# A change to a kernel

A Trainium2 kernel in raw Bass. Each change is traced through the code before it is run; then its result is given, and at the end why.

## The inputs

From the reference program:

~~~python
D_MODEL = 1024
BATCH = 1
SEQ = 1024
DEPTH = 1
CHUNK = 64
EPS = 1e-6
SB_HEADS = 8
SB_HEAD_DIM = 64
SB_WIDTH = SB_HEADS * SB_HEAD_DIM
SB_BLOCK = 128
DN_HEADS = 4
DN_HEAD_DIM = 128
DN_WIDTH = DN_HEADS * DN_HEAD_DIM
CONV_WIDTH = 4
DN_CHUNK = CHUNK
ADA_SCALE = 0.3
IN_SIZES = [SB_WIDTH] * 4 + [DN_WIDTH] * 4 + [DN_HEADS] * 2 + [D_MODEL] * 2
IN_COLS = sum(IN_SIZES)
IN_SPLITS = [int(s) for s in np.cumsum(IN_SIZES)[:-1]]
kernel_name = "hybrid_stickbreak_gated_deltanet_block"
_drawn_inputs = setup_inputs
def setup_inputs(seed: int = 0) -> dict:
    key = jax.random.key(seed)
    ks = jax.random.split(key, 16)
    f32 = jnp.float32
    D = D_MODEL
    nrm = lambda k, shape, s: jax.random.normal(k, shape, f32) * s
    dt = jnp.exp(jax.random.uniform(ks[10], (DEPTH, DN_HEADS), f32, math.log(1e-3), math.log(1e-1)))
    return {
        "x": nrm(ks[0], (BATCH, SEQ, D), 1.0),
        "c": nrm(ks[1], (BATCH, D), 1.0),
        "ada_w": nrm(ks[2], (DEPTH, D, 3 * D), ADA_SCALE * D ** -0.5),
        "ada_b": nrm(ks[3], (DEPTH, 3 * D), 0.02),
        "norm_g": 1.0 + nrm(ks[4], (DEPTH, D), 0.02),
        "w_in": nrm(ks[5], (DEPTH, D, IN_COLS), D ** -0.5),
        "sb_q_g": 1.0 + nrm(ks[6], (DEPTH, SB_HEAD_DIM), 0.02),
        "sb_k_g": 1.0 + nrm(ks[7], (DEPTH, SB_HEAD_DIM), 0.02),
        "conv_w": nrm(ks[8], (DEPTH, CONV_WIDTH, 3 * DN_WIDTH), CONV_WIDTH ** -0.5),
        "dn_a_log": jnp.log(jax.random.uniform(ks[9], (DEPTH, DN_HEADS), f32, 1.0, 16.0)),
        "dn_dt_bias": dt + jnp.log(-jnp.expm1(-dt)),
        "dn_norm_g": 1.0 + nrm(ks[11], (DEPTH, DN_HEAD_DIM), 0.02),
        "w_branch_sb": nrm(ks[12], (DEPTH, SB_WIDTH, D), SB_WIDTH ** -0.5),
        "w_branch_dn": nrm(ks[13], (DEPTH, DN_WIDTH, D), DN_WIDTH ** -0.5),
        "w_out": nrm(ks[14], (DEPTH, D, D), D ** -0.5),
    }
def setup_inputs(seed=0):
    import zlib
    import numpy as np
    out = dict(_drawn_inputs(seed))
    spreads = {}
    factors = {'ada_b': 6.337,
     'norm_g': 8.0,
     'sb_q_g': 8.0,
     'sb_k_g': 8.0,
     'dn_a_log': 6.049,
     'dn_dt_bias': 2.745,
     'dn_norm_g': 8.0}
    for name, (base, spread) in spreads.items():
        noise = np.random.default_rng([zlib.crc32(name.encode()), seed]).standard_normal(out[name].shape)
        drawn = base * np.exp(spread * noise) if base else spread * noise
        out[name] = __import__('jax').numpy.asarray(drawn.astype(out[name].dtype))
    for name, factor in factors.items():
        out[name] = (out[name] * factor).astype(out[name].dtype)
    return out
~~~

## The kernel

This version passes the check below. Parts that the changes do not touch are left out, as marked.

~~~python
from contextlib import ExitStack
import numpy as np
import concourse.bass as bass
from concourse import mybir
F32 = mybir.dt.float32
F32R = mybir.dt.float32r
ALU = mybir.AluOpType
ACT = mybir.ActivationFunctionType
X = mybir.AxisListType.X
P = 128
EPS = 1e-6
MASKED = -(2.0 ** 100)
# ... lines 13 to 28 left out
def hybrid_block(nc, x, c, ada_w, ada_b, norm_g, w_in, sb_q_g, sb_k_g, conv_w, dn_a_log, dn_dt_bias,
                 dn_norm_g, w_branch_sb, w_branch_dn, w_out, const, out, upto=99):
    _, S, D = x.shape
    ST, KT = S // P, D // P
    SBW, DNW = w_branch_sb.shape[1], w_branch_dn.shape[1]
    HD = sb_q_g.shape[1]
    SBH = SBW // HD
# ... lines 36 to 38 left out
    assert (S, D, HD, DND, TAPS) == (1024, 1024, 64, 128, 4) and SBW == DNW == 512
# ... lines 40 to 49 left out
    with ctx:
# ... lines 51 to 97 left out
        r.at = over_h.at
# ... lines 99 to 109 left out
        gain = r("gain", [P, 3, HD])
# ... lines 111 to 114 left out
        qk = r("qk", [P, 2, 3, 2, S], F32R)
# ... lines 116 to 171 left out
        after = high("after", [P, P], F32R)
# ... lines 173 to 216 left out
        def cast(ap):
            return ap.bitcast(F32)
# ... lines 219 to 295 left out
        def pe_0(pe):
# ... lines 297 to 299 left out
            for _ in range(WARM):
# ... lines 301 to 315 left out
        def halves_of(kt):
            return (slice(0, S),) if kt else (slice(0, 512), slice(512, S))
# ... lines 318 to 338 left out
        def act_0(act):
# ... lines 340 to 355 left out
            def keep_turned(half, kt):
                act.wait_ge(xt_mm, KT * half + kt + 1)
                nc.scalar.copy(hturn[:, kt, 512 * half:512 * half + 512], turned(half, kt)).then_inc(xt_ok, 1)
            def high_w(q):
                act.wait_ge((const_in, w1_in[0], w1_in[1], w1_in[1])[q], 32 if q else 64)
                kts = slice(2 * q, 2 * q + 2)
                nc.scalar.copy(w1hi[:, :, kts, 0:256], w1raw[:, :, kts, 0:256]).then_inc(w1q_hi if q < 2 else w1_hi, 1)
# ... lines 363 to 369 left out
            def modulate(kt):
# ... lines 371 to 379 left out
                for cols in halves_of(kt):
                    for h in (hst[:, kt % 2], hhi[:, kt]):
                        t = nc.scalar.activation(h[:, cols], hturn[:, kt, cols], ACT.Identity, bias=shift[:, kt:kt + 1],
# ... lines 383 to 408 left out
        def dve_0(dve):
# ... lines 410 to 425 left out
            def low_h(kt):
                for i, cols in enumerate(halves_of(kt)):
                    dve.wait_ge(hf_ok, kt + 2 if kt else i + 1)
                    nc.vector.tensor_tensor(hlo[:, kt, cols], hst[:, kt % 2, cols], cast(hhi[:, kt, cols]),
                                            ALU.subtract).then_inc(hlo_ok, 1)
            def low_w(q):
                dve.wait_ge(w1q_hi if q < 2 else w1_hi, q % 2 + 1)
                kts = slice(2 * q, 2 * q + 2)
                nc.vector.tensor_tensor(w1lo[:, :, kts, 0:256], w1raw[:, :, kts, 0:256], cast(w1hi[:, :, kts, 0:256]),
                                        ALU.subtract).then_inc(w1q_lo if q < 2 else w1_lo, 1)
# ... lines 436 to 485 left out
        def low_1(pool, ch):
# ... lines 487 to 489 left out
            nc.gpsimd.tensor_tensor(low_of(ch)[:, :, 0:n], w1raw[:, ch % 2, :, 0:n], cast(high_of(ch)[:, :, 0:n]),
                                    ALU.subtract).then_inc(w1_lo, 1)
        def low_2(dve):
            dve.wait_ge(w1_hi, 3)
            nc.vector.tensor_tensor(w1lo2, w1raw[:, 0, :, 0:256], cast(w1hi2), ALU.subtract).then_inc(w1_lo, 1)
# ... lines 495 to 500 left out
        def sp_1(sp):
            sp.dma_start(gain[:, 0], sb_q_g.to_broadcast([P, HD])).then_inc(par1_in, 16)
            sp.dma_start(gain[:, 1], sb_k_g.to_broadcast([P, HD])).then_inc(par1_in, 16)
# ... lines 504 to 523 left out
        def half_v(i):
            return slice(256 * i, 256 * i + 256)
# ... lines 526 to 569 left out
                pe.wait_ge(w1_lo, ch + 1)
                for st in range(ST):
                    n = (ch - 1) * ST + st
                    pe.wait_ge(r_ok, n - 2 if ch == 2 and st < 4 else n - 3)
                    for kt in range(KT):
                        h_hi, h_lo = (h[:, kt, P * st:P * st + P] for h in (hhi, hlo))
                        if ch == NCH - 1:
                            t = three(bank(n % 4)[:, 0:width_1(ch)], h_hi, h_lo, high_of(ch)[:, kt, 0:width_1(ch)],
                                      low_of(ch)[:, kt, 0:width_1(ch)], kt == 0, kt == KT - 1)
                            continue
                        nc.tensor.matmul(bank(n % 4), h_hi, both_of(ch)[:, :, kt], start=kt == 0, stop=False,
                                         skip_group_check=True)
                        t = nc.tensor.matmul(bank(n % 4)[:, 0:256], h_lo, high_of(ch)[:, kt, 0:256], start=False,
                                             stop=kt == KT - 1, skip_group_check=True)
                    t.then_inc(r_mm, 1)
        def act_1(act):
            for st in range(ST):
                act.wait_ge(r_mm, st + 1)
                t = (st + 2) % FIRST if st < FIRST else st
                nc.scalar.copy(rows[:, 0, t, :], bank(t)).then_inc(r_ok, 1)
            for n in range(ST, (NCH - 1) * ST):
                ch, st = n // ST + 1, n % ST
                if ch == NCH - 1 and st == 0:
                    act.wait_ge(gate_mm, 1)
                    nc.scalar.copy(gate[:], psum[:, 5:7, :].rearrange("p a b -> p (a b)"))
                act.wait_ge(r_mm, n + 1)
                if ch == NCH - 1:
                    nc.scalar.copy(ba[:, st, :], bank(n % 4)[:, 256:256 + WB])
                    act.wait_ge(join_ok, n - 2 * ST + 1)
                    nc.scalar.copy(rows[:, 2, st, 256:512], bank(n % 4)[:, 0:256]).then_inc(r_ok, 1)
                else:
                    if ch == 4:
                        act.wait_ge(join_ok, n - 2 * ST + 1)
                    nc.scalar.copy(rows[:, 1 if ch == 2 else 2, st], bank(n % 4)).then_inc(r_ok, 1)
                if n in (2 * ST + 7, 4 * ST + 1):
                    act.wait_ge(ss1_ok, 1 if n < 4 * ST else 2)
                    link(act, act_chain, nc.scalar.activation(y1[:], ss1[:], ACT.Ln, bias=eps_ap[:, 0:1], scale=1.0 / HD))
                    nc.scalar.activation(y1[:], y1[:], ACT.Exp, scale=-0.5).then_inc(y1_ok, 1)
                    if n >= 4 * ST:
                        act.preload_act_table_set("sigmoid_and_others")
        def dve_1(dve):
            def gate_sum(g):
                dve.wait_ge(adag_in[g % 2], 16 * (g // 2 + 1))
                weighted_sum(dve, gacc[:, P * g:P * g + P], adag[:, g % 2], gate_part)
            def squares(part):
                for st in range(ST):
                    t = nc.vector.tensor_tensor(sq1[:, st % 2], rows[:, part, st], rows[:, part, st], ALU.mult)
                    link(dve, dve_chain, t)
                    t = nc.vector.tensor_reduce(ss1[:, SBH * st:SBH * (st + 1)],
                                                sq1[:, st % 2].rearrange("p (h d) -> p h d", d=HD), X, ALU.add)
                t.then_inc(ss1_ok, 1)
            def normalize(part):
                dve.wait_ge(y1_ok, part + 1)
                link(dve, dve_chain, newton(dve, ss1[:], 1.0 / HD, EPS, y1[:], (nt1[:, 0], nt1[:, 1]),
                                            rstd1[:].rearrange("p s h -> p (s h)")))
                for st in range(ST):
                    v = rows[:, part, st].rearrange("p (h d) -> p h d", d=HD)
                    t = nc.vector.tensor_tensor(v, v, rstd1[:, st, :, None].to_broadcast([P, SBH, HD]), ALU.mult)
                    if part:
                        link(dve, dve_chain, t)
                        t = nc.vector.tensor_tensor(v, v, gain[:, 2, None, :].to_broadcast([P, SBH, HD]), ALU.mult)
                if part:
                    t.then_inc(n1_ok, 1)
            high_1(dve, 2)
            low_2(dve)
            high_1(dve, 3)
            dve.wait_ge(par1_in, 64)
            nc.vector.scalar_tensor_tensor(out=gain[:, 2], in0=gain[:, 0], scalar=float(HD) ** -0.5, in1=gain[:, 1],
                                           op0=ALU.mult, op1=ALU.mult)
            for g in range(GG // 2):
                gate_sum(g)
            high_1(dve, 4)
            for g in range(GG // 2, GG):
                gate_sum(g)
            dve.wait_ge(par1_in, 80)
            dve.wait_ge(gate_part, GG)
            nc.vector.tensor_tensor(gacc[0:1, :], gacc[0:1, :], adab[0:1, :], ALU.add).then_inc(gacc_ok, 1)
            dve.wait_ge(r_ok, ST)
            squares(0)
            normalize(0)
# ... lines 650 to 658 stand in the diff
                    pool.wait_ge(join_ok, (ch - 2) * ST)
                for st in range(ST):
                    pool.wait_ge(r_ok, (ch - 1) * ST + st + 1)
                    both = rows[:, 1 if ch == 2 else 2, st]
                    nc.gpsimd.tensor_tensor(rows[:, ch // 2, st, 256 * (ch % 2):256 * (ch % 2) + 256],
                                            both[:, 0:256], both[:, 256:512], ALU.add).then_inc(join_ok, 1)
            low_1(pool, 3)
            join(2)
            low_1(pool, 4)
            join(3)
            low_1(pool, 5)
            join(4)
            pool.wait_ge(r_mm, (NCH - 2) * ST)
            split_lo(pool, 0)
        NF = 2 * ZT + 2 * KT
        F2 = 2
        wbs_v = w_branch_sb[0].rearrange("(t p) n -> p t n", p=P)
        wbd_v = w_branch_dn[0].rearrange("(t p) n -> p t n", p=P)
        columns = [COL_SBZ + P * i for i in range(ZT)] + [COL_DNZ + P * i for i in range(ZT)]
        for i in range(KT):
            columns += [COL_MSB + P * i, COL_MDN + P * i]
        columns[F2:F2] = [COL_DN + P * i for i in range(CT)]
        tiles = [[(0, KT, w_v[:, :, n:n + P])] for n in columns]
        for i in range(KT):
            tiles.append([(0, ZT, wbs_v[:, :, P * i:P * i + P]), (ZT, KT, wbd_v[:, :, P * i:P * i + P])])
        w3_in, w3_hi, w3_lo = sem("w3_in"), sem("w3_hi"), sem("w3_lo")
        T3, T4, T6 = F2, F2 + CT, CT + NF
        loaded = [16 * sum(len(parts) for parts in tiles[:i + 1]) for i in range(len(tiles))]
        (br_mm, sg_ok, tg_ok, yt_ok) = (sem("m_" + n) for n in ("br_mm", "sg_ok", "tg_ok", "yt_ok"))
        d_mm, z_mm4 = sem("d_mm"), sem("z_mm4")
        def used(eng, i):
            if T3 <= i < T4:
                eng.wait_ge(d_mm, 2 * (i - T3 + 1))
            elif i < T6:
                eng.wait_ge(z_mm4, 2 * ((i if i < T3 else i - CT) + 1))
            else:
                eng.wait_ge(br_mm, 2 * (i - T6) + 2)
        def weights(i):
            return tuple(w3x) if i == 1 else (w3hi[:, i % 2], w3lo[:, i % 2])
        def load_w3(sp, i):
            if i >= 1:
                sp.wait_ge(w3_lo, i)
            for a, b, src in tiles[i]:
                sp.dma_start(w3raw[:, a:b], src).then_inc(w3_in, 16)
        def split_hi(dve, i):
            dve.wait_ge(w3_in, loaded[i])
            if i >= 2:
                used(dve, i - 2)
            nc.vector.tensor_copy(weights(i)[0], w3raw[:]).then_inc(w3_hi, 1)
        def split_lo(pool, i):
            pool.wait_ge(w3_hi, i + 1)
            if i >= 2:
                used(pool, i - 2)
            hi, lo = weights(i)
            nc.gpsimd.tensor_tensor(lo, w3raw[:], cast(hi), ALU.subtract).then_inc(w3_lo, 1)
        def have_w3(pe, i):
            pe.wait_ge(w3_hi, i + 1)
            pe.wait_ge(w3_lo, i + 1)
        def project(out_, i, half, k0=0, k1=KT, moving=(hhi, hlo), ends=(True, True)):
            hi, lo = weights(i)
            for kt in range(k0, k1):
                for m, (a, b) in enumerate(((hi, 0), (hi, 1), (lo, 0))):
                    t = nc.tensor.matmul(out_, a[:, kt, :], moving[b][:, kt, 512 * half:512 * half + 512],
                                         start=(ends[0] and kt == k0 and m == 0),
                                         stop=(ends[1] and kt == k1 - 1 and m == 2))
            return t
        zc_ok = sem("zc_ok")
        z_out = [sem(f"z_out{i}") for i in range(2)]
        PRE, MID, HOP, SOLVE, BACK, LEVEL, SCAN, TAIL = 3, 6, 32, 36, 40, 12, 11, 8
        AT_MID = PRE * ST
        AT_HOP = AT_MID + MID * ST
        AT_SOLVE = AT_HOP + HOP
        AT_BACK = AT_SOLVE + SOLVE
        AT_LEVEL = AT_BACK + BACK
        AT_SCAN = AT_LEVEL + LEVEL
        AT_TAIL = AT_SCAN + SCAN * ST
        BEFORE = 16
        PIECES = 2 * KT
        NPIECES = NF * PIECES
        AFTER = (F2 * PIECES + BEFORE + AT_TAIL + TAIL) // KT
# ... lines 739 to 750 left out
                pe.wait_ge(zc_ok, n // KT - 1)
            t = project(fill_bank(n // KT), i, half, kt, kt + 1, ends=(kt == 0, kt == KT - 1))
            if kt == KT - 1:
                t.then_inc(z_mm4, 1)
        def store_z(act, m, staged):
            act.wait_ge(zc_ok, m + 1)
            half = z_dram[m // 2, :, 512 * (m % 2):512 * (m % 2) + 512].rearrange("p (a b) -> p a b", b=P)
            act.dma_start(half, staged).then_inc(z_out[m % 2], 16)
        FILL_BANK = 6
        fill_at = {-1: 8, 0: 8, 65: 2}
        fill_at.update({17 + 3 * j: 1 for j in range(PIECES - 2)})
        def fill_2(pe, step):
            done = sum(k for at, k in fill_at.items() if at < step)
            for n in range(done, done + fill_at.get(step, 0)):
                i, half, kt = n // PIECES, n // KT % 2, n % KT
                if n % PIECES == 0:
                    have_w3(pe, i)
                if kt == 0 and n:
                    pe.wait_ge(zc_ok, n // KT)
                t = project(bank(FILL_BANK), i, half, kt, kt + 1, ends=(kt == 0, kt == KT - 1))
                if kt == KT - 1:
                    t.then_inc(z_mm4, 1)
        def copy_fill_2(act, step):
            done = sum(k for at, k in fill_at.items() if at <= step)
            if fill_at.get(step, 0) and done % KT == 0:
                m = done // KT - 1
                act.wait_ge(z_mm4, m + 1)
                if m >= 1:
                    act.wait_ge(z_out[(m - 1) % 2], 16 * ((m + 1) // 2))
                nc.scalar.copy(zst2, bank(FILL_BANK).rearrange("p (a b) -> p a b", b=P)).then_inc(zc_ok, 1)
                store_z(act, m, zst2)
        def copy_z(act, n):
            if n % KT == KT - 1:
                act.wait_ge(z_mm4, n // KT + 1)
                if n // KT >= 2:
                    act.wait_ge(z_out[n // KT % 2], 16 * (n // KT // 2))
                nc.scalar.copy(zst[:, n // KT % 2], fill_bank(n // KT)).then_inc(zc_ok, 1)
                store_z(act, n // KT, zst[:, n // KT % 2].rearrange("p (a b) -> p a b", b=P))
            if n % PIECES == 11 and n // PIECES != AFTER // 2 and fill_tile(n) + 2 <= T6:
                load_w3(act, fill_tile(n) + 2)
        def next_hi(dve, n):
            if n % PIECES == 3:
                split_hi(dve, fill_tile(n) + 1)
        def next_lo(pool, n):
            if n % PIECES == 4:
                split_lo(pool, fill_tile(n) + 1)
        steps = [(pair, qb, head) for pair in range(PAIRS) for qb in range(ST - 1, -1, -1) for head in range(2)]
        NST = len(steps)
        PER = 2 * ST
        def keys(n):
            return P * (steps[n][1] + 1)
        def chunks(n):
            return range(steps[n][1] // 4 + 1)
        tile_of, first_tile = {}, []
        for n in range(NST):
            first_tile.append(len(tile_of))
            for a in chunks(n):
                tile_of[n, a] = len(tile_of)
        first_tile.append(len(tile_of))
        groups = [[ST * pair + i for i in some] for pair in range(PAIRS) for some in ((0,), (1,), (2,), (3,), (4, 5), (6, 7))]
        group_of = {m: j for j, ms in enumerate(groups) for m in ms}
        ending = {ms[-1]: j for j, ms in enumerate(groups)}
        reader = {t: group_of[n // 2] for (n, a), t in tile_of.items()}
        TURNS = ((1, 0), (1, 1), (0, 1), (0, 0))
        def turn_at(n):
            k = n % PER - ST
            return 4 * (n // PER + 1) + k if 0 <= k < 4 and n // PER + 1 < PAIRS else None
        (c2_in, c2_ok, e_in, dv_ok, ve_mm, ve_ok, z_mm, keep_ok, scan_ok, q_mm, fh_ok, fl_ok, dup_ok, t_mm, w_ok,
         v_mm, o_ok) = (sem("a_" + n) for n in (
             "c2_in", "c2_ok", "e_in", "dv_ok", "ve_mm", "ve_ok", "z_mm", "keep_ok", "scan_ok", "q_mm", "fh_ok",
             "fl_ok", "dup_ok", "t_mm", "w_ok", "v_mm", "o_ok"))
        o_out = [sem(f"a_o_out{i}") for i in range(2)]
        def z_cols(n):
            return psum[:, 2 * (n % 2):2 * (n % 2) + 2, :].rearrange("p a b -> p (a b)")[:, 0:keys(n)]
        def turn_bank(u):
            return bank((4, 5, 0, 7)[u] if u < 4 else 1 + 2 * (u % 2))
        def t_cols(n, a):
            return bank(4 + tile_of[n, a] % 2)[:, 0:min(512, keys(n) - 512 * a)]
        def o_cols(m):
            return bank(7)[:, P * (m % 2):P * (m % 2) + P]
# ... lines 831 to 842 stand in the diff
            sp.wait_ge(vd_out, 48)
            sp.dma_start(vE[:], v_dram[1:1 + S].rearrange("(t p) n -> t p n", p=P)[:, P - 1]).then_inc(e_in, 16)
            load_shifted(sp, 1)
            load_w3(sp, 1)
            for n in range(NST + 5):
                if n == 2 * PER:
                    load_w3(sp, 2)
                if n == 3 * PER + ST:
# ... lines 851 to 857 stand in the diff
                        sp.wait_ge(o_ok, m + 1)
                        sp.dma_start(o_dram[pair, :, P * qb:P * qb + P], ost[:, m % 2]).then_inc(o_out[m % 2], 16)
            for b in range(2):
                sp.wait_ge(o_out[b], 16 * NST // 4)
                sp.wait_ge(z_out[b], 16 * F2)
        def pe_2(pe):
            def turn(u):
                part, half = TURNS[u % 4]
                if u >= 4:
                    pe.wait_ge(fl_ok, u - 1)
                elif u == 2:
                    pe.wait_ge(r_ok, (NCH - 1) * ST)
                for j in range(4):
                    f = turn_r(turn_bank(u)[:, P * j:P * j + P],
                               rowsr[:, part, 4 * half + j, P * (u // 4):P * (u // 4) + P])
                f.then_inc(q_mm, 1)
            def scores(n):
                pair, qb, head = steps[n]
                if n == PER:
                    pe.wait_ge(c2_ok, 3)
# ... lines 878 to 883 stand in the diff
                    pe.wait_ge(keep_ok, n - 1)
                q, k_hi, k_lo = (qk[:, pair % 2, i, head] for i in range(3))
                for c0 in range(0, keys(n), 512):
                    c1 = min(c0 + 512, keys(n))
                    z = bank(2 * (n % 2) + c0 // 512)
                    nc.tensor.matmul(z[:, 0:c1 - c0], q[:, P * qb:P * qb + P], k_hi[:, c0:c1], start=True,
                                     stop=False, skip_group_check=True)
                    m = nc.tensor.matmul(z[:, 0:c1 - c0], q[:, P * qb:P * qb + P], k_lo[:, c0:c1], start=False,
                                         stop=True, skip_group_check=True)
                m.then_inc(z_mm, 1)
            def flips(n):
                pe.wait_ge(scan_ok, n + 1)
                for a in chunks(n):
                    t = tile_of[n, a]
                    if t >= 2:
                        pe.wait_ge(w_ok, t - 1)
                    for kb_ in range(4 * a, min(4 * a + 4, steps[n][1] + 1)):
                        f = turn_r(t_cols(n, a)[:, P * (kb_ - 4 * a):P * (kb_ - 4 * a) + P],
                                   stickr[:, n % NC, P * kb_:P * kb_ + P])
                    f.then_inc(t_mm, 1)
            def values(j):
                last = groups[j][-1]
                pair = steps[2 * last][0]
                pe.wait_ge(w_ok, first_tile[2 * last + 2])
                pe.wait_ge(dv_ok, pair + 1)
                pe.wait_ge(ve_ok, 1)
                if groups[j][0]:
                    pe.wait_ge(o_ok, groups[j][0])
                for m in groups[j]:
                    qb = steps[2 * m][1]
                    for kb_ in range(qb + 1):
                        for head in range(2):
                            h0 = HD * head
                            v = nc.tensor.matmul(o_cols(m)[h0:h0 + HD],
                                                 rows[:, 2, kb_, P * pair + h0:P * pair + h0 + HD],
                                                 wT_slots[tile_of[2 * m + head, kb_ // 4] % NW][:, kb_ % 4],
                                                 start=kb_ == 0, stop=kb_ == qb, skip_group_check=True)
                v.then_inc(v_mm, 1)
            pe.wait_ge(n1_ok, 1)
            pe.wait_ge(r_ok, (NCH - 2) * ST + 1)
            for u in range(4):
                turn(u)
            fill_2(pe, -1)
            pe.wait_ge(c2_ok, 1)
            scores(0)
            scores(1)
            for n in range(NST + 5):
                if n == 2:
                    pe.wait_ge(e_in, 16)
                    for pair in range(PAIRS):
                        t = nc.tensor.transpose(bank(7)[:, ST * pair:ST * pair + ST], vE[:, P * pair:P * pair + P],
                                                ident[0:ST, 0:ST])
                    t.then_inc(ve_mm, 1)
                if n + 2 < NST:
                    scores(n + 2)
                fill_2(pe, n)
                if turn_at(n) is not None:
                    turn(turn_at(n))
                if n >= 4 and n % 2 == 0 and (n - 4) // 2 in ending:
                    values(ending[(n - 4) // 2])
                if 1 <= n <= NST:
                    flips(n - 1)
        def act_2(act):
            def high(u):
                pp, part, cols = half_of(u)
# ... lines 949 to 954 stand in the diff
            def keep(n):
                act.wait_ge(z_mm, n + 1)
                if n >= NC:
                    act.wait_ge(t_mm, first_tile[n - NC + 1])
                nc.scalar.activation(stick[:, n % NC, 0:keys(n)], z_cols(n), ACT.Sigmoid, scale=-1.0).then_inc(keep_ok, 1)
            def copy_w(n, a):
                t = tile_of[n, a]
                act.wait_ge(t_mm, t + 1)
                if t >= NW:
                    act.wait_ge(v_mm, reader[t - NW] + 1)
                w = min(512, keys(n) - 512 * a)
                nc.scalar.copy(wT_slots[t % NW][:, 0:w // P], t_cols(n, a).rearrange("p (a b) -> p a b", b=P)).then_inc(w_ok, 1)
            def copy_out(m):
                pair, qb, _ = steps[2 * m]
                act.wait_ge(v_mm, group_of[m] + 1)
                if m == 0:
                    act.wait_ge(ve_ok, 1)
                if m >= 2:
                    act.wait_ge(o_out[m % 2], 16 * (m // 2))
                nc.scalar.activation(ost[:, m % 2], o_cols(m), ACT.Identity,
                                     bias=vTe[:, pair, qb:qb + 1]).then_inc(o_ok, 1)
            for u in range(4):
                high(u)
            copy_fill_2(act, -1)
            keep(0)
            keep(1)
            for n in range(NST + 6):
                if n >= 5 and n % 2 and (n - 5) // 2 in ending:
                    for m in groups[ending[(n - 5) // 2]]:
                        copy_out(m)
                if n + 2 < NST:
                    keep(n + 2)
                if turn_at(n) is not None:
                    high(turn_at(n))
                if 1 <= n <= NST:
                    for a in chunks(n - 1):
                        copy_w(n - 1, a)
                copy_fill_2(act, n)
        def dve_2(dve):
# ... lines 994 to 999 stand in the diff
                                                cast(qk[0:HD, pp, part, head, cols]), ALU.subtract)
                t.then_inc(fl_ok, 1)
            def scan(n):
                dve.wait_ge(keep_ok, n + 1)
                p_ = stick[:, n % NC, 0:keys(n)][:, ::-1]
                nc.vector.tensor_tensor_scan(p_, p_, floor[:, S - keys(n):S][:, ::-1], 1.0, ALU.mult,
                                             ALU.max).then_inc(scan_ok, 1)
            for u in range(4):
                low(u)
            dve.wait_ge(c2_in, 16)
            dve.wait_ge(c2_ok, 2)
            scan(0)
            for n in range(1, NST + 1):
                if n < NST:
                    scan(n)
                if n == 2:
                    dve.wait_ge(ve_mm, 1)
                    nc.vector.tensor_copy(vTe[:].rearrange("p a b -> p (a b)"), bank(7)[:, 0:PAIRS * ST]).then_inc(ve_ok, 1)
                if turn_at(n - 1) is not None:
                    low(turn_at(n - 1))
                if n in (13, 2 * PER + 13):
                    split_hi(dve, 1 if n == 13 else 2)
            split_hi(dve, T3 + 1)
        def pool_2(pool):
            nc.gpsimd.memset(cast(qk[HD:P, 0, 2]), 0.0).then_inc(c2_ok, 1)
            pool.wait_ge(c2_ok, 1)
            nc.gpsimd.memset(floor[:, 0:S - P], 0.0).then_inc(c2_ok, 1)
            pool.wait_ge(c2_ok, 2)
            for pair in range(PAIRS):
                if pair % 2 == 0:
                    pool.wait_ge(v_in[pair // 2], 16)
                v = rows[:, 2, :, P * pair:P * pair + P]
                nc.gpsimd.tensor_tensor(v, vsh[pair // 2][:, :, P * (pair % 2):P * (pair % 2) + P], v,
                                        ALU.subtract).then_inc(dv_ok, 1)
# ... lines 1034 to 1041 stand in the diff
                 "QS qe Y xs xr SU S AV o so oy on OT aOT pre const bias cum e4 state")
        g = {n: sem("g_" + n) for n in names.split()}
        (pad_ok, tap_ok, cv_ok) = (sem("d_" + n) for n in ("pad_ok", "tap_ok", "cv_ok"))
        pre_a, pre_b = sem("pre_a"), sem("pre_b")
        def decays_exp(act):
            act.wait_ge(pre_a, 1)
            nc.scalar.activation(expa[:], alog[:], ACT.Exp)
            nc.scalar.activation(tmpa[:, 0], tmpa[:, 0], ACT.Exp, scale=-1.0)
            link(act, act_chain, nc.scalar.activation(ldec[:], ldec[:], ACT.Exp))
            nc.scalar.activation(ldec[:], ldec[:], ACT.Ln, bias=1.0).then_inc(pre_b, 1)
        def decays_in(dve):
            ch = lambda ins: link(dve, dve_chain, ins)
            b_in, a_in = ba[:, :, 0:DNH], ba[:, :, DNH:2 * DNH]
            t0, t1 = tmpa[:, 0], tmpa[:, 1]
            ch(nc.vector.tensor_scalar(t0, b_in, -80.0, None, ALU.max))
            ch(nc.vector.tensor_tensor(t1, a_in, dtb[:, None, :].to_broadcast([P, ST, DNH]), ALU.add))
            nc.vector.tensor_scalar(ldec[:], t1, EXP_MAX, None, ALU.min).then_inc(pre_a, 1)
            dve.wait_ge(pre_b, 1)
            ch(nc.vector.tensor_tensor(t1, t1, ldec[:], ALU.max))
            ch(nc.vector.tensor_scalar(t0, t0, 1.0, None, ALU.add))
            ch(nc.vector.reciprocal(beta[:], t0))
            ch(nc.vector.scalar_tensor_tensor(out=ldec[:], in0=t1, scalar=-1.0,
                                              in1=expa[:, None, :].to_broadcast([P, ST, DNH]), op0=ALU.mult,
                                              op1=ALU.mult))
            ch(nc.vector.tensor_copy(ldec_hi[:], ldec[:]))
            nc.vector.tensor_tensor(ldec_lo[:], ldec[:], cast(ldec_hi[:]), ALU.subtract)
            dve.drain().then_inc(g["pre"], 1)
        def pe_3(pe):
            for i in range(CT):
                have_w3(pe, T3 + i)
                for half in range(2):
                    n = 2 * i + half
                    if n >= 4:
                        pe.wait_ge(pad_ok, n - 3)
                    project(bank(n % 4), T3 + i, half).then_inc(d_mm, 1)
            pe.wait_ge(g["pre"], 1)
            pe.wait_ge(g["const"], 16)
            for j, m in enumerate((c4raw[:, 1], c4raw[:, 2], ones[:])):
                t = nc.tensor.matmul(bank(7)[:, 32 * j:32 * j + 32], m, ldec[:].rearrange("p s h -> p (s h)"),
                                     start=True, stop=True)
            t.then_inc(g["cum"], 1)
        def act_3(act):
            decays_exp(act)
            for i in range(CT + 1):
                if i < CT:
                    for half in range(2):
                        n = 2 * i + half
                        act.wait_ge(d_mm, n + 1)
                        if i == 0 and half == 0:
                            act.wait_ge(tap_ok, 1)
                        if i >= 2 and half == 0:
                            act.wait_ge(tap_ok, 1 + TAPS * (i - 1))
                        nc.scalar.copy(xpad[:, i % 2, TAPS - 1 + 512 * half:TAPS - 1 + 512 * half + 512],
                                       bank(n % 4)).then_inc(pad_ok, 1)
                if i >= 1:
                    act.wait_ge(tap_ok, 1 + TAPS * i)
                    nc.scalar.activation(dnT[:, i - 1, :], cacc[:, (i - 1) % 2], ACT.Silu).then_inc(cv_ok, 1)
        def dve_3(dve):
            nc.vector.memset(xpad[:, :, 0:TAPS - 1], 0.0).then_inc(tap_ok, 1)
            decays_in(dve)
            for i in range(CT):
                if i >= 1:
                    split_hi(dve, T3 + i + 1)
                dve.wait_ge(pad_ok, 2 * i + 2)
                if i == 0:
                    dve.wait_ge(tap_ok, 1)
                if i >= 2:
                    dve.wait_ge(cv_ok, i - 1)
                acc = cacc[:, i % 2]
                tap = [paramT[:, V_CW + CT * k + i:V_CW + CT * k + i + 1] for k in range(TAPS)]
                nc.vector.tensor_scalar(acc, xpad[:, i % 2, 0:S], tap[0], None, ALU.mult).then_inc(tap_ok, 1)
                for k in range(1, TAPS):
                    dve.wait_ge(tap_ok, 1 + TAPS * i + k)
                    nc.vector.scalar_tensor_tensor(out=acc, in0=xpad[:, i % 2, k:k + S], scalar=tap[k], in1=acc,
                                                   op0=ALU.mult, op1=ALU.add).then_inc(tap_ok, 1)
        def pool_3(pool):
            for i in range(2, CT + 1):
                split_lo(pool, T3 + i)
        def flat(t):
            return t.rearrange("p h d -> p (h d)")
# ... lines 1122 to 1127 left out
        def sp_4(sp):
            def to_blocks(half):
                sp.wait_ge(g["AT"], ST // 2 * (half + 1))
                n = slice(NB // 2 * half, NB // 2 * (half + 1))
# ... lines 1132 to 1141 left out
            def inverses_in():
                sp.wait_ge(g["iout"], 32)
                for b in range(4):
                    part = slice(32 * b, 32 * b + 32)
# ... lines 1146 to 1164 left out
        def band(b):
            return slice(32 * b, 32 * b + 32)
# ... lines 1167 to 1352 left out
        def act_4(act):
# ... lines 1354 to 1372 left out
            def copy_below_32(q):
                act.wait_ge(g["T32"], q + 1)
                for a in (1, 3):
                    t = nc.scalar.copy(T32[band(a), NB // 2 * q:NB // 2 * (q + 1)].rearrange("p n i -> p (n i)"),
                                       bank(4 + q)[band(a)])
                t.then_inc(g["c32"], 1)
            def copy_turn_64(e):
# ... lines 1380 to 1382 left out
                nc.scalar.copy(X64[:].rearrange("p n i -> p (n i)"), bank(4)[0:64]).then_inc(g["x64"], 1)
            def copy_below_64(e):
# ... lines 1385 to 1387 left out
                nc.scalar.copy(T64[64:P].rearrange("p n i -> p (n i)"), bank(5)[64:P]).then_inc(g["c64"], 1)
            def copy_keys(r):
# ... lines 1390 to 1392 left out
                nc.scalar.copy(flat(kr[:, r % 2]), bank(5)).then_inc(g["kc"], 1)
# ... lines 1394 to 1413 left out
            def copy_out_t(r):
                act.wait_ge(g["OT"], r + 1)
                nc.scalar.copy(dnT[:, 0:DNH, P * r:P * r + P], by_head(bank(r % 2))).then_inc(g["aOT"], 1)
# ... lines 1417 to 1548 left out
                    nc.vector.tensor_tensor(v, v, along(fo[:, 0, r]), ALU.mult).then_inc(g["on"], 1)
# ... lines 1550 to 1599 left out
        def pool_4(pool):
# ... lines 1601 to 1603 left out
            def log_decays(r):
                if r >= 1:
                    pool.wait_ge(g["D"], r)
                for m, part in enumerate((cast(ldec_hi[:, r]), ldec_lo[:, r])):
# ... lines 1608 to 1627 left out
        def load_gating(sp, step):
# ... lines 1629 to 1648 left out
            if ZT + 1 <= step < ZT + 3:
                kts = slice(KT // 2 * (step - ZT - 1), KT // 2 * (step - ZT))
# ... lines 1651 to 1654 left out
        def high_part(act, i):
            act.wait_ge(g_ok, i + 1)
            nc.scalar.copy(ohi[:, i, :], zraw[:, i, :]).then_inc(ohi_ok, 1)
# ... lines 1658 to 1684 left out
        def dve_5(dve):
            def low_part(i):
                dve.wait_ge(ohi_ok, i + 1)
                nc.vector.tensor_tensor(olo[:, i, :], zraw[:, i, :], cast(ohi[:, i, :]), ALU.subtract).then_inc(olo_ok, 1)
# ... lines 1689 to 1743 left out
        def rows_of(half):
            return slice(512 * half, 512 * half + 512)
# ... lines 1746 to 1759 left out
        def pool_6(pool):
            def low(n):
                pool.wait_ge(y_hi, n + 1)
                nc.gpsimd.tensor_tensor(hlo[:, n // 2, rows_of(n % 2)], sg[:, n // 2 % 2, 0, rows_of(n % 2)],
                                        cast(hhi[:, n // 2, rows_of(n % 2)]), ALU.subtract).then_inc(y_lo, 1)
# ... lines 1765 to 1772 left out
        def split_w7(dve, n):
            half, kts = n // 2, slice(KT // 2 * (n % 2), KT // 2 * (n % 2 + 1))
# ... lines 1775 to 1778 left out
            nc.vector.tensor_tensor(w7lo[half][:, kts], raw, cast(w7hi[half][:, kts]), ALU.subtract).then_inc(w7_lo, 1)
        def sp_7(sp):
            sp.wait_ge(br_mm, 2 * KT)
            for n in range(2 * ST + 4):
# ... lines 1783 to 1786 left out
                if n in (1, 2):
                    kts = slice(KT // 2 * (n - 1), KT // 2 * n)
# ... lines 1789 to 1826 left out
        def _(sp):
# ... lines 1828 to 1847 left out
        def _(pe):
            run(pe, pe_0, pe_1, pe_2, pe_3, pe_4, pe_6, pe_7)
        @block.scalar
        def _(act):
            run(act, act_0, act_1, act_2, act_3, act_4, act_5, act_6)
        @block.vector
        def _(dve):
            run(dve, dve_0, dve_1, dve_2, dve_3, dve_4, dve_5, dve_6, dve_7)
        @block.gpsimd
        def _(pool):
# ... lines 1858 to 1871 left out
~~~

## The check

Each version is built for the chip and then run in the instruction-level simulator with its race detector on. The run must end, and the outputs must be finite and agree with the reference within bounds. A version can fail by a data race, a semaphore race, a deadlock, NaN or inf, wrong values, a read of memory that it has not written, or a refusal by the build. The simulator fills memory that was never written with NaN and refuses most reads of bytes that still belong to an earlier tile. The race detector takes semaphore waits and drains, with what follows from them, as order. Queue order serves between TensorE's matmuls and transposes, except in the row-tile case below; on another engine it does not order a compute instruction's write after an earlier compute instruction's read, whatever the distance. It also counts as data races, when nothing orders them, two engines on one PSUM bank and 32-partition quadrant, reads included; two matmuls from different row tiles of one tiling mode into one bank and quadrant; and two Pool instructions in which different Q7 cores both read or both write the same 16 partitions, the cores being counted from each operand's start partition. A wait on an engine's compute instruction covers its earlier compute instructions. Most reads of SBUF or PSUM bytes last written under another tensor's name are refused, padding included.

## Change 1, to the kernel above

~~~diff
--- before.py
+++ after.py
@@ -650,9 +650,9 @@
             high_1(dve, 5)
             dve.wait_ge(join_ok, 2 * ST)
             squares(1)
+            normalize(1)
             dve.wait_ge(r_mm, (NCH - 2) * ST)
             split_hi(dve, 0)
-            normalize(1)
         def pool_1(pool):
             def join(ch):
                 if ch > 2:
@@ -831,12 +831,26 @@
         def half_of(u):
             part, half = TURNS[u % 4]
             return u // 4 % 2, part, slice(512 * half, 512 * half + 512)
+        def wide(u):
+            return u >= 4 and half_of(u)[1] == 1
+        def heads_in(u):
+            return 16 + 48 * (2 * (u // 4 - 1) + u % 4 + 1)
         def sp_2(sp):
             sp.dma_start(floor[:, S - P:S], const_v[:, 6]).then_inc(c2_in, 16)
             def second_half(u):
                 pp, _, cols = half_of(u)
                 sp.wait_ge(fh_ok, u + 1)
                 sp.dma_start(cast(qk[HD:P, pp, 1, :, cols]), cast(qk[0:HD, pp, 1, :, cols])).then_inc(dup_ok, 16)
+            def part_heads(u):
+                pp, _, cols = half_of(u)
+                k_hi, k_lo = (cast(qk[:, pp, i, :, cols]) for i in (1, 2))
+                sp.wait_ge(fh_ok, u + 1)
+                for rows_ in (slice(0, HD), slice(HD, P)):
+                    sp.dma_start(k_hi[rows_, 1], k_hi[HD:P, 0]).then_inc(c2_in, 16)
+                sp.wait_ge(fl_ok, u + 1)
+                sp.dma_start(k_lo[0:HD, 1], k_lo[HD:P, 0]).then_inc(c2_in, 16)
+                sp.wait_ge(c2_in, heads_in(u))
+                sp.dma_start(k_hi[HD:P, 0], k_hi[0:HD, 0]).then_inc(dup_ok, 16)
             for u in range(2):
                 second_half(u)
             store_v(sp, 1)
@@ -851,7 +865,7 @@
                     load_w3(sp, T3 + 1)
                 u = turn_at(n)
                 if u is not None and u % 4 < 2:
-                    second_half(u)
+                    part_heads(u)
                 if n >= 5 and n % 2 and (n - 5) // 2 in ending:
                     for m in groups[ending[(n - 5) // 2]]:
                         pair, qb, _ = steps[2 * m]
@@ -878,6 +892,8 @@
                 if n % PER == 0:
                     pe.wait_ge(fl_ok, 4 * pair + 3)
                     pe.wait_ge(dup_ok, 32 * (pair + 1))
+                    if pair:
+                        pe.wait_ge(c2_ok, 3 + 2 * pair)
                 if n % PER == 1:
                     pe.wait_ge(fl_ok, 4 * pair + 4)
                 if n >= 2:
@@ -949,6 +965,9 @@
                 act.wait_ge(q_mm, u + 1)
                 if u == 4:
                     act.wait_ge(dv_ok, PAIRS)
+                if wide(u):
+                    nc.scalar.copy(qk[:, pp, 1, 0, cols], turn_bank(u)).then_inc(fh_ok, 1)
+                    return
                 for head in range(2):
                     t = nc.scalar.copy(qk[0:HD, pp, part, head, cols], turn_bank(u)[HD * head:HD * head + HD])
                 t.then_inc(fh_ok, 1)
@@ -994,6 +1013,12 @@
             def low(u):
                 pp, part, cols = half_of(u)
                 dve.wait_ge(fh_ok, u + 1)
+                if wide(u):
+                    if u == 4:
+                        dve.wait_ge(c2_ok, 3)
+                    nc.vector.tensor_tensor(qk[:, pp, 2, 0, cols], turn_bank(u), cast(qk[:, pp, 1, 0, cols]),
+                                            ALU.subtract).then_inc(fl_ok, 1)
+                    return
                 for head in range(2):
                     out_ = qk[0:HD, pp, 2, head, cols] if part else qk[HD:P, pp, 0, head, cols]
                     t = nc.vector.tensor_tensor(out_, turn_bank(u)[HD * head:HD * head + HD],
@@ -1034,8 +1059,16 @@
             pool.wait_ge(dv_ok, PAIRS)
             nc.gpsimd.memset(cast(qk[HD:P, 1, 2]), 0.0).then_inc(c2_ok, 1)
             pool.wait_ge(c2_ok, 3)
+            def clear(u):
+                pp, _, cols = half_of(u)
+                pool.wait_ge(c2_in, heads_in(u))
+                nc.gpsimd.memset(cast(qk[HD:P, pp, 2, 0, cols]), 0.0).then_inc(c2_ok, 1)
+            clear(4)
+            clear(5)
             pool.wait_ge(q_mm, 8)
             split_lo(pool, 1)
+            for u in (8, 9, 12, 13):
+                clear(u)
             split_lo(pool, 2)
             split_lo(pool, T3 + 1)
         names = ("tr sq y n uld vt va D dec G AT mout bin sub iout vin T32 c32 Y32 v32 X64 x64 T64 c64 Y64 v64 ktr kc KS R "
~~~

### Trace

1. The hunks, in order.
- dve_1: `normalize(1)` moves ahead of the `r_mm` wait and `split_hi(dve, 0)`; touches `rows[:, 1]`, `n1_ok`, `w3_hi`.
- New `wide(u)` and `heads_in(u)`, a count on `c2_in`.
- sp_2: `part_heads(u)`, three SBUF-to-SBUF DMAs on `c2_in` and one on `dup_ok`, over `qk[:, pp, 1]` and `qk[:, pp, 2]`.
- sp_2 loop: `second_half(u)` becomes `part_heads(u)`.
- `scores`: new wait `c2_ok >= 3 + 2 * pair`.
- `high`: one 128-partition copy from `turn_bank(u)` into `qk[:, pp, 1, 0, cols]`.
- `low`: one 128-partition subtract into `qk[:, pp, 2, 0, cols]`, with a `c2_ok >= 3` wait at u = 4.
- pool_2: `clear(u)` memsets `qk[HD:P, pp, 2, 0, cols]`, waits `c2_in`, increments `c2_ok`.

2. Indices. ST = 8, PER = 16, NST = 64 (four pairs of 64-wide heads). `turn_at(n)` gives u = 4..7 at n = 8..11, u = 8..11 at n = 24..27, u = 12..15 at n = 40..43. Part is 1 for u % 4 in (0, 1), so wide u are 4, 5, 8, 9, 12, 13. pp is 1, 1, 0, 0, 1, 1; cols is 512:1024 for u % 4 = 0 and 0:512 for u % 4 = 1.

3. The moved `normalize(1)`. It waits `y1_ok >= 2`, which act_1 raises at n = 33 after `ss1_ok >= 2` from `squares(1)`, just before it on DVE. That path does not pass through `split_hi(dve, 0)`. `n1_ok` now fires before `split_hi(dve, 0)`; readers of tile 0 go through `have_w3` and `split_lo`, which wait `w3_hi` themselves. No cycle and no lost order.

4. Counts on `c2_in`. The floor DMA gives 16; each `part_heads` adds 48. `heads_in`: u = 4 gives 64, 5 gives 112, 8 gives 160, 9 gives 208, 12 gives 256, 13 gives 304. Each equals the full sum of all DMAs issued so far. Can a later DMA fill a count? `part_heads(u + 1)` is issued only after `sp.wait_ge(c2_in, heads_in(u))`, so each threshold needs every earlier DMA complete.

5. The old wait `dve.wait_ge(c2_in, 16)` now shares the semaphore. The first new increment follows `fh_ok >= 5`. `high(4)` stands in ACT iteration n = 8, after `keep(10)`, which waits `t_mm >= first_tile[10 - NC + 1]` when 10 >= NC, and in any case after `copy_w(0, a)` at n = 1, which waits `t_mm`. `flips(0)` waits `scan_ok >= 1`, and `scan(0)` follows DVE's wait on 16. So the wait at 16 is passed before any new increment is issued.

6. Values for u = 4. `turn_bank(4)` = bank 1 holds head 0 on partitions 0:64, head 1 on 64:128. ACT writes both highs into `k_hi[:, 0]`. The two DMAs copy `k_hi[HD:P, 0]` to both halves of `k_hi[:, 1]`. DVE writes both lows into `k_lo[:, 0]`; the third DMA moves head 1's low to `k_lo[0:HD, 1]`. The fourth DMA writes head 0's high into `k_hi[HD:P, 0]`, and `clear` zeroes `k_lo[HD:P, 0]`. `k_lo[HD:P, 1]` keeps the zeros of the first memsets; no new line writes it. The final layout equals the old one.

7. The fourth DMA overwrites `k_hi[HD:P, 0]`, read by two DMAs and by DVE's subtract. It follows `sp.wait_ge(fl_ok, u + 1)` and `sp.wait_ge(c2_in, heads_in(u))`, which cover all three readers. `clear(u)` waits the same count, and the third DMA was issued after `fl_ok >= u + 1`, so DVE's write and the DMA's read both come first.

8. `low(4)` writes `qk[HD:P, 1, 2, 0]` over Pool's memset `qk[HD:P, 1, 2]`; `dve.wait_ge(c2_ok, 3)` orders it, and `low(5)` follows that wait. `low(8)` writes `qk[HD:P, 0, 2, 0]`, last written by the first memset (DVE has seen `c2_ok >= 2`). `low(12)` overwrites what `clear(4)` zeroed: `fh_ok >= 13` follows `q_mm >= 13`, and PE passed `c2_ok >= 5` in `scores(16)` earlier. Ordered.

9. Overwrites against earlier `scores` reads. u = 8 replaces pair 0's keys, read by `scores(0..15)`. `turn(8)` is issued at n = 24, after them, and a wait on `q_mm >= 9` covers earlier TensorE instructions. ACT, then SP through `fh_ok`, DVE through `fh_ok`, and Pool through `c2_in` all inherit that. For u = 12, `scores(31)` was issued at n = 29, before `turn(12)` at n = 40.

10. Readers. `scores(16 * pair)` waits `dup_ok >= 32 * (pair + 1)`; `part_heads` adds 16 once, as `second_half` did, and the fourth DMA follows the other three, so `k_hi[:, 1]` and `k_lo[0:HD, 1]` are covered. Next-pair increments need a `turn` issued after this wait. `c2_ok`: 3 after the memsets, 5 after `clear(5)`, 7 after `clear(9)`, 9 after `clear(13)`, matching 5, 7, 9. `c2_ok` is raised only by Pool in the printed lines.

11. Deadlock on Pool. `clear(4)` needs `low(4)`, which needs `c2_ok >= 3`, raised before it. `high(4)` waits `dv_ok >= PAIRS`, also earlier. `split_lo(pool, 1)` needs `q_mm >= 8` and `split_hi(dve, 1)` at DVE n = 13; PE first needs tile 1 at fill piece 16. `fill_at` gives 16 pieces by step 0 and piece 16 at step 17. `clear(8)`, `clear(9)` then need turns at n = 24, 25, after step 17.

12. `split_lo(pool, 2)` now follows `clear(13)` (turn at n = 41). Who needs `w3_lo >= 3`? `load_w3(sp, T3 + 1)` = tile 3, at SP n = 56, after SP's `part_heads(13)` at n = 41. `split_hi(dve, 2)` stands at DVE n = 45, after `low(13)` at n = 42, and waits `z_mm4 >= 2`, met early. `load_w3(sp, 2)` at n = 32 waits `w3_lo >= 2` from `split_lo(pool, 1)`, before `clear(8)`. No cycle.

13. Deadlock on SP. `part_heads(4)` at n = 8 now also waits `fl_ok >= 5`. `low(4)` is at DVE n = 9 after `scan(9)`, needing `keep(9)` at ACT n = 7. ACT's earlier `copy_out(m)` waits `o_out` of m - 2, issued by SP at an earlier step: `copy_out(1)` at n = 7 has no such wait; `copy_out(2)` at n = 9 waits SP's n = 5 store. `high(5)` follows it and is free. For u = 8, ACT n = 23 does m = 9 and waits m = 7, stored at SP n = 19. `low(9)` needs `keep(26)` at ACT n = 24 and `high(9)` at n = 25, after `copy_out(10)`, which waits m = 8, stored at n = 21. The pattern repeats at 40, 41.

14. PSUM and operands. ACT and DVE read banks 1 and 3 in turn through `fh_ok`; `turn(u)` still waits `fl_ok >= u - 1`, and `scores(n + 2)` reaches bank 1 again only at qb = 7 after `fl_ok >= 4 * pair + 3`. DVE has one PSUM input and one SBUF input, both from partition 0. The DMAs use `cast` on both sides, so no cast on SP. Runs are 512 contiguous floats. All accesses stay under the name `qk`.

15. Pool neighbours. `clear(4)` and `clear(5)` write partitions 64:128 from the same start partition, so the same cores, on disjoint columns. The preceding memset is waited by `c2_ok >= 3`. `split_lo` starts at partition 0 and writes partitions 64:128 with cores 4..7, while `clear`, counted from its start, uses cores 0..3. No Pool wait lies between `clear(5)` and `split_lo(pool, 1)` directly. `pool.wait_ge(q_mm, 8)` is `turn(7)` at n = 11, before PE's `c2_ok >= 5` wait at n = 14. `w3_hi >= 2` comes from DVE n = 13, after `scan(13)`, from `scores(13)`, also before that wait; `used` is skipped for i = 1. Nothing orders the two.

16. The other pairs. `split_lo(1)` against `clear(8)`: SP waited `w3_lo >= 2` only at n = 32, but PE's `have_w3(pe, 1)` at step 17 precedes `turn(8)`, so it is ordered. `clear(13)` against `split_lo(2)`: `w3_hi >= 3` comes at DVE n = 45 from `scores(45)`; PE waits `c2_ok >= 9` only in `scores(48)`. Unordered too.

17. The stated rule counts two Pool instructions where different cores both write the same 16 partitions, with no condition on bytes. `clear(5)` (cores 0..3 on 64:128) and `split_lo(pool, 1)` (cores 4..7) meet it, and the printed waits leave them unordered. The explicit `pool.wait_ge(c2_ok, 3)` after the old memset supplied exactly this order and has no counterpart after `clear`. Counts, values and deadlock close; the forecast is a data race at that pair.

Verdict before the run: it fails with a data race (chance of passing: 42 in 100).

### Result

The version failed with a data race.

~~~text
RaceCondition: Serialization hazard (Pool instruction with Q7 core 0 writing SBUF partitions 64-79 then Pool instruction with Q7 core 4 writing SBUF partitions 64-79): the earlier instruction is Pool instruction #42 and engine Pool is only synchronized with Pool instructions through #40 when the current instruction issues; two Q7 cores both reading, or both writing, the same 16 SBUF partitions at the same time can corrupt data and hang the Pool engine (seen on trn2 hardware). Make the Pool engine wait for the earlier instruction's completion before it issues the current one.
Earlier instruction:
I-9461 :  PL Memset wait:S[a_c2_in]>=112 out=[dt.float32@qk_89_set+797184:[[12288, 64], [1, 512]]] mode=Const constant=0  update:S[a_c2_ok]++1
Current instruction:
I-9464 :  PL TensorTensor wait:S[w3_hi]>=2 out=[dt.float32r@rowsr_95_set+4224:[[12288, 128], [512, 8], [1, 128]]] in=[dt.float32@w3raw_93_set:[[1024, 128], [1, 1024]], dt.float32@rowsr_95_set+128:[[12288, 128], [512, 8], [1, 128]]] op=AluOpType.subtract  update:S[w3_lo]++1
~~~

## Trying a fix

Steps 15 and 17 found this pair: I-9461 is `clear(5)`, waiting `c2_in >= 112`, and I-9464 is `split_lo(pool, 1)`, waiting `w3_hi >= 2`. Step 16 names the same gap after `clear(13)`. Pool must wait for its own `c2_ok` counts, 5 and 9.

~~~diff
--- before.py
+++ after.py
@@ -1066,8 +1066,10 @@
             clear(4)
             clear(5)
+            pool.wait_ge(c2_ok, 5)
             pool.wait_ge(q_mm, 8)
             split_lo(pool, 1)
             for u in (8, 9, 12, 13):
                 clear(u)
+            pool.wait_ge(c2_ok, 9)
             split_lo(pool, 2)
             split_lo(pool, T3 + 1)
~~~

`c2_ok` is 3 before the clears, 5 after `clear(5)` and 9 after `clear(13)`, so each new wait covers every earlier Pool memset before `split_lo` issues. Both wait on increments already issued by Pool, so no cycle arises. The reverse pair, `split_lo(pool, 1)` before `clear(8)`, is ordered through PE. The remaining risk is a later fault hidden by the early stop, perhaps in left-out lines that relied on the old place of `normalize(1)`. Chance of passing: 84 in 100.

The patched version passed the check.

The run confirms the two completion waits in the simulator; the patched version was not run on a chip. The patch cures the fault with real order and keeps the whole change. It gives up the overlap of each `split_lo` with the clears issued before it. The wait for 9 repairs the pair of step 16, but no run reported that pair or tested the second added wait alone.

## Why change 1 failed

The deciding rule comes from the check and the message: Q7 cores count from each operand's start partition, whatever the tensor. In the original kernel `pool.wait_ge(c2_ok, 3)` ordered the memset of partitions 64:128 before `split_lo`. The message reports corruption and hangs on trn2; the Trainium skill, "GPSIMD Engine Reference", agrees that consecutive Pool instructions are no barrier.

The trace in hindsight. Step 15 found the unordered pair and step 17 decided it, with the cause that the message reports.

Step 2 is false in "cols is 512:1024 for u % 4 = 0 and 0:512 for u % 4 = 1". `TURNS` starts `(1, 0), (1, 1)`, so u % 4 = 0 gives 0:512 and u % 4 = 1 gives 512:1024. The message's offset confirms it: 797184 = 64 × 12288 + 10752, and 10752 is column 512 of `qk[:, 1, 2, 0]`. No later step depended on it.

Step 15 assumed that the left-out `w3x` spans 128 partitions; I-9464 shows it does. Its "No Pool wait lies between `clear(5)` and `split_lo(pool, 1)` directly" holds only for a wait on the memset's completion: `pool.wait_ge(q_mm, 8)` does stand between them, as the step's next sentence says.

Step 16's second fault, `clear(13)` against `split_lo(pool, 2)`, was not reached in the failing run; the patched version closes it with `c2_ok >= 9`. Its pass supports the trace's findings on counts, values and deadlock in the simulator.

To carry over. When a change adds or moves a Pool instruction, compare it with the Pool instructions before and after it, even those on other tensors. Where different Q7 cores, counted from each operand's start partition, both read or both write the same 16 partitions, a wait on the earlier one's completion, direct or through another engine, or an explicit drain of Pool must come before the later one.
